# A change to a kernel

A Trainium2 kernel in Tile. Each change is traced through the code before it is run; then its result is given, and at the end why.

## The inputs

From the reference program:

~~~python
D_MODEL = 2048
BATCH = 1
SEQ = 256
DEPTH = 2
HEAD_DIM = 64
N_Q_HEADS = 16
N_KV_HEADS = 4
Q_PER_KV = N_Q_HEADS // N_KV_HEADS
ATTN_WIDTH = N_Q_HEADS * HEAD_DIM
KV_WIDTH = N_KV_HEADS * HEAD_DIM
WINDOW = 128
BLOCK = 128
ROPE_THETA = 10000.0
SGU_GROUPS = 8
SGU_GROUP_DIM = 128
SGU_WIDTH = SGU_GROUPS * SGU_GROUP_DIM
CHUNK = 128
N_BRANCHES = 2
D_FF = ((-(-8 * D_MODEL // 3) + 255) // 256) * 256
IN_WIDTH = ATTN_WIDTH + 2 * KV_WIDTH + 2 * SGU_WIDTH + N_BRANCHES * D_MODEL
EPS = 1e-6
kernel_name = "hybrid_gated_swa_sgu_block"
_drawn_inputs = setup_inputs
def setup_inputs(seed: int = 0) -> dict:
    key = jax.random.key(seed)
    ks = jax.random.split(key, 17)
    D = D_MODEL
    def nrm(k, shape, scale):
        return jax.random.normal(k, shape, jnp.float32) * scale
    return {
        "x": nrm(ks[0], (BATCH, SEQ, D), 1.0),
        "mix_norm": 1.0 + nrm(ks[1], (DEPTH, D), 0.02),
        "w_in": nrm(ks[2], (DEPTH, D, IN_WIDTH), D ** -0.5),
        "q_norm": 1.0 + nrm(ks[3], (DEPTH, HEAD_DIM), 0.02),
        "k_norm": 1.0 + nrm(ks[4], (DEPTH, HEAD_DIM), 0.02),
        "sinks": nrm(ks[5], (DEPTH, N_Q_HEADS), 0.5),
        "sgu_ln_g": 1.0 + nrm(ks[6], (DEPTH, SGU_WIDTH), 0.02),
        "sgu_ln_b": nrm(ks[7], (DEPTH, SGU_WIDTH), 0.02),
        "w_spatial": nrm(ks[8], (DEPTH, SGU_GROUPS, CHUNK, CHUNK), 0.5 * CHUNK ** -0.5),
        "b_spatial": 1.0 + nrm(ks[9], (DEPTH, SGU_GROUPS, CHUNK), 0.02),
        "w_attn_branch": nrm(ks[10], (DEPTH, ATTN_WIDTH, D), ATTN_WIDTH ** -0.5),
        "w_sgu_branch": nrm(ks[11], (DEPTH, SGU_WIDTH, D), SGU_WIDTH ** -0.5),
        "w_out": nrm(ks[12], (DEPTH, D, D), D ** -0.5),
        "ffn_norm": 1.0 + nrm(ks[13], (DEPTH, D), 0.02),
        "w_gate": nrm(ks[14], (DEPTH, D, D_FF), D ** -0.5),
        "w_up": nrm(ks[15], (DEPTH, D, D_FF), D ** -0.5),
        "w_down": nrm(ks[16], (DEPTH, D_FF, D), D_FF ** -0.5),
    }
def setup_inputs(seed=0):
    import zlib
    import numpy as np
    out = dict(_drawn_inputs(seed))
    spreads = {}
    factors = {'mix_norm': 4.044,
     'q_norm': 8.0,
     'k_norm': 8.0,
     'sinks': 197.044,
     'sgu_ln_g': 24.456,
     'sgu_ln_b': 24.146,
     'b_spatial': 5.525,
     'ffn_norm': 10.292}
    for name, (base, spread) in spreads.items():
        noise = np.random.default_rng([zlib.crc32(name.encode()), seed]).standard_normal(out[name].shape)
        drawn = base * np.exp(spread * noise) if base else spread * noise
        out[name] = __import__('jax').numpy.asarray(drawn.astype(out[name].dtype))
    for name, factor in factors.items():
        out[name] = (out[name] * factor).astype(out[name].dtype)
    return out
~~~

## The kernel

This version passes the check below.

~~~python
from contextlib import ExitStack, nullcontext
import concourse.bass as bass
import concourse.tile as tile
from concourse import mybir
from concourse.masks import make_identity
from concourse._compat import with_exitstack
F32 = mybir.dt.float32
F32R = mybir.dt.float32r
AF = mybir.ActivationFunctionType
ALU = mybir.AluOpType
AX = mybir.AxisListType
P = 128
NT = 2
S = P * NT
D = 2048
DEPTH = 2
HD = 64
NQ = 16
NKV = 4
QW = NQ * HD
KVW = NKV * HD
G = 8
SW = G * P
FF = 5632
CW = 512
NCH = D // CW
EPS = 1e-6
B = 32
W_LOAD = 7
ROUNDS = ((0, 4), (4, 8), (8, 11))
WINO = 0
WINO_NORM = 5, 6, 8, 9, 10, 11
WINO_IN = 6, 7, 8, 12, 13, 14
WINO_FIRST = 6, 7, 8, 9, 10, 11
WINO_MIX = 6, 7, 9, 10, 11, 13
WINO_HID = 7, 8, 17, 18, 19, 20
WINO_END = 7, 8, 12, 13, 14, 15
W_SPLIT = 4
W_TWO = 24
SGU_SUMS = 2
W_SUM = 6
W_FIRST, N_FIRST = 3, 10
N_WARM = 8
TT = 1
K_TURN = 7
Q_TURN = 7
Q_FIRST = 17
Q_STEP = 5
LOAD_BY = (2, 4, 5, 5)
FIRST_PART = [[(("kv", 0),), (("q", 0),)] + early + [(("v", 0),), (("v", 1),), (("gate", 1), ("u", 0)), (("u", 1), ("gate", 2)),
                                                  (("gate", 3), ("gate", 4))]
              for early in ([(("q", 1),), (("gate", 0),)], [(("q", 1), ("gate", 0))])]
GELU_A = 0.044715
GELU_C = 0.7978845608028654
@with_exitstack
def hybrid_trunk(ctx: ExitStack, tc: tile.TileContext, x, mix_norm, w_in, q_norm, k_norm, sinks,
                 sgu_ln_g, sgu_ln_b, w_spatial, b_spatial, w_attn_branch, w_sgu_branch, w_out,
                 ffn_norm, w_gate, w_up, w_down, cosine, sine, out):
    nc = tc.nc
    const = ctx.enter_context(tc.tile_pool(name="const", bufs=1))
    lay = ctx.enter_context(tc.tile_pool(name="lay", bufs=1))
    big = ctx.enter_context(tc.tile_pool(name="big", bufs=25))
    wraw = ctx.enter_context(tc.tile_pool(name="wraw", bufs=5))
    wsp = ctx.enter_context(tc.tile_pool(name="wsp", bufs=4))
    tmp = ctx.enter_context(tc.tile_pool(name="tmp", bufs=5))
    turned = ctx.enter_context(tc.tile_pool(name="turned", bufs=TT))
    small = ctx.enter_context(tc.tile_pool(name="small", bufs=4))
    ps_acc = ctx.enter_context(tc.tile_pool(name="ps_acc", bufs=4, space=bass.MemoryType.PSUM))
    ps_tr = ctx.enter_context(tc.tile_pool(name="ps_tr", bufs=2, space=bass.MemoryType.PSUM))
    ps_at = ctx.enter_context(tc.tile_pool(name="ps_at", bufs=2, space=bass.MemoryType.PSUM))
    names = [0]
    def nm(s):
        names[0] += 1
        return f"{s}_{names[0]}"
    def slot(shape, dt=F32, name="s"):
        return big.tile(shape, dt, tag="s4", name=nm(name))
    def temp(shape=(P, CW), name="t"):
        return tmp.tile(list(shape), F32, tag="t2", name=nm(name))
    def tiny(n, name, bufs=None):
        return small.tile([P, n], F32, tag=f"{name}{n}", name=nm(name), bufs=bufs)
    def cols_of(w_ap, n):
        return [w_ap[:, j * CW:(j + 1) * CW] for j in range(n)]
    O_KV, O_U, O_V, O_GATE = QW, QW + 2 * KVW, QW + 2 * KVW + SW, QW + 2 * KVW + 2 * SW
    NF = FF // CW
    class Plan:
        def __init__(self, key, head, body):
            self.key, self.head, self.body = key, head, body
            self.left = len(head) + len(body)
            self.paired = bool(head)
            self.opened, self.acc, self.calls = set(), {}, None
            for e in head + body:
                e["plan"] = self
            for e in body:
                if e["tag"] == "G":
                    self.last_g = e
    raw_no = [0]
    def load_of(w, h, tag="raw"):
        raw_no[0] += 1
        return raw_no[0], w, h, tag
    def half(w, h, tag):
        ld = load_of(w, h)
        return dict(tag=tag, h=h, loads=[ld], src=ld[0])
    def single(key, w):
        return Plan(key, [], [half(w, h, "X") for h in range(w.shape[0] // (2 * P))])
    def pair(key, wa, wb, by_unit=False, last_later=False, two=False):
        head, p3 = [], []
        both = (WINO, WINO + 1) if two else (WINO,)
        for w in both:
            h1, h2 = 2 * w, 2 * w + 1
            l11, l12, l21, l22 = (load_of(m, h, t if w == WINO else "slot")
                                  for m, h, t in ((wa, h1, "k11"), (wb, h1, "k12"), (wa, h2, "k21"), (wb, h2, "k22")))
            k11, k12, k21, k22 = l11[0], l12[0], l21[0], l22[0]
            head.append([dict(tag="P1", loads=[l11, l12], src=k11),
                         dict(tag="P5", loads=[], sums=[(k11, k12, k11)], src=k11),
                         dict(tag="P2", loads=[l21, l22], src=k21),
                         dict(tag="P6", loads=[], sums=[(k11, k22, k11)], src=k11),
                         dict(tag="P7", loads=[], sums=[(k12, k22, k12)], src=k12),
                         dict(tag="P4", loads=[], sums=[(k21, k21, k11)], src=k21)])
            p3.append(dict(tag="P3", loads=[], src=k22))
            for e in head[-1] + p3[-1:]:
                e["unit"], e["done"] = w, w == both[-1]
        head = [e for es in zip(*head) for e in es]
        rest = [h for h in range(wa.shape[0] // (2 * P)) if h // 2 not in both]
        g, u = [half(wa, h, "G") for h in rest], [half(wb, h, "U") for h in rest]
        body = g[:3] + p3 + g[3:] + u
        g[1]["then"] = "open"
        if last_later:
            body = g[:3] + p3 + g[3:4] + u[:2] + g[4:] + u[2:]
        if by_unit:
            body = g[:2] + p3 + u[:2]
            g[0]["then"] = g[1].pop("then")
            for i in range(2, len(rest), 2):
                body += g[i:i + 2] + u[i:i + 2]
        return Plan(key, head, body)
    plans = []
    for l in range(DEPTH):
        wl = w_in[l]
        def of_in(kind, c):
            o = {"kv": O_KV, "q": 0, "v": O_V, "u": O_U, "gate": O_GATE}[kind] + c * CW
            return wl[:, o:o + CW]
        for f in FIRST_PART[l]:
            plans.append((single if len(f) == 1 else pair)(("in", l), *(of_in(*c) for c in f)))
        c_ = cols_of(w_attn_branch[l], NCH)
        plans += [pair(("att", l), c_[j], c_[j + 1]) for j in range(0, NCH, 2)]
        c_ = cols_of(w_sgu_branch[l], NCH)
        plans += [single(("sgu", l), c_[0]), pair(("in", l), of_in("gate", 5), of_in("gate", 6)),
                  pair(("sgu", l), c_[1], c_[2]), single(("in", l), of_in("gate", 7)), single(("sgu", l), c_[3])]
        c_ = cols_of(w_out[l], NCH)
        plans += [pair(("mix", l), c_[j], c_[j + 1], last_later=j == 0) for j in range(0, NCH, 2)]
        for r, (f0, f1) in enumerate(ROUNDS):
            for f in range(f0, f1):
                plans.append(pair(("ffn", l), w_gate[l, :, f * CW:(f + 1) * CW], w_up[l, :, f * CW:(f + 1) * CW], f == 0,
                                  two=r > 0 and f - f0 < 3))
            c_ = cols_of(w_down[l, f0 * CW:f1 * CW, :], NCH)
            plans += [pair(("hid", l, r), c_[j], c_[j + 1], j == 0) for j in range(0, NCH, 2)]
    entries = []
    for p in plans:
        if p.head:
            h, n = p.head, 9 if len(p.head) > 6 else 6 if len(ahead.body) > 5 else 4
            t = [entries.pop() for _ in range(n)][::-1]
            if n == 9:
                order = t[:1] + h[:2] + t[1:3] + h[2:4] + t[3:5] + h[6:8] + h[4:6] + t[5:7] + h[8:10] + t[7:9] + h[10:]
                for i in range(2):
                    h[2 + i]["loads"], h[4 + i]["loads"] = h[4 + i]["loads"], []
            elif n == 6:
                order = [t[0], h[0], t[1], h[1], t[2], t[3], h[3], h[2], t[4], h[4], t[5], h[5]]
            else:
                order = [h[0], t[0], h[1], t[1], h[3], h[2], t[2], h[4], t[3], h[5]]
            if n != 9:
                ahead_of = order[order.index(h[3]) - 1]
                ahead_of["loads"] = ahead_of["loads"] + h[2]["loads"]
                h[2]["loads"] = []
            entries += order
        entries += p.body
        ahead = p
    class Stream:
        def __init__(self):
            self.raws, self.parts = {}, []
            self.asked = self.summed = self.at = 0
            self.behind = None
        def load(self, upto):
            while self.asked < min(upto, len(entries)):
                for key, w, h, tag in entries[self.asked]["loads"]:
                    raw = (slot([P, 2, CW], name="raw") if tag == "slot" else
                           wraw.tile([P, 2, CW], F32, tag=tag, name=nm("raw"), bufs=None if tag == "raw" else 1))
                    src = w[2 * h * P:2 * (h + 1) * P, :].rearrange("(k p) n -> p k n", p=P)
                    if self.raws:
                        self.loaded = nc.sync.dma_start(raw, src)
                    else:
                        for i in range(2):
                            self.loaded = nc.sync.dma_start(raw[:, i:i + 1], src[:, i:i + 1])
                    self.raws[key] = raw
                self.asked += 1
        def add(self, upto):
            while self.summed < min(upto, len(entries)):
                for d, x, y in entries[self.summed].get("sums", ()):
                    with tc.issue_after(self.last.ins):
                        self.last = nc.vector.tensor_tensor(out=self.raws[d], in0=self.raws[x], in1=self.raws[y],
                                                            op=ALU.subtract)
                self.summed += 1
        def split(self, upto):
            while len(self.parts) < min(upto, len(entries)):
                e = entries[len(self.parts)]
                raw = self.raws[e["src"]]
                hi = wsp.tile([P, 2, CW], F32R, tag="hi", name=nm("whi"))
                lo = wsp.tile([P, 2, CW], F32R, tag="lo", name=nm("wlo"))
                one = len(self.parts) < 2
                for i in ([slice(0, 1), slice(1, 2)] if one else [slice(0, 2)]):
                    if not self.parts and i.start == 0:
                        nc.vector.tensor_copy(hi[:, i, :], raw[:, i, :])
                    else:
                        with tc.issue_after(self.behind.ins) if self.behind else nullcontext():
                            self.high = nc.scalar.activation(hi[:, i, :], raw[:, i, :], AF.Copy)
                    self.last = nc.vector.tensor_tensor(out=lo[:, i, :], in0=raw[:, i, :], in1=hi[:, i, :].bitcast(F32),
                                            op=ALU.subtract)
                self.parts.append((hi, lo))
        def next(self):
            self.load(self.at + W_LOAD)
            self.split(self.at + (W_FIRST if self.at < N_FIRST else W_SPLIT))
            self.add(self.at + W_SUM)
            self.at += 1
            return self.parts[self.at - 1]
    stream = Stream()
    steps = []
    slot_no = [0]
    def after(n, fn):
        steps.append((slot_no[0] + n, fn))
    def tick():
        slot_no[0] += 1
        due = [s for s in steps if s[0] <= slot_no[0]]
        steps[:] = [s for s in steps if s[0] > slot_no[0]]
        for _, fn in sorted(due, key=lambda s: s[0]):
            with tc.issue_after(stream.last.ins):
                fn()
    xs = const.tile([P, NT, D], F32, name="xs")
    for c in range(NCH):
        for t in range(NT):
            nc.sync.dma_start(xs[:, t, c * CW:(c + 1) * CW],
                              x[0, t * P:(t + 1) * P, c * CW:(c + 1) * CW])
        stream.load(LOAD_BY[c])
    first_rows = temp((16, P), "first_rows")
    nc.scalar.dma_start(first_rows, mix_norm[0].rearrange("(k p) -> k p", p=P))
    ident = const.tile([P, P], F32, name="ident")
    make_identity(nc, ident)
    warm = temp((P, P), "warm")
    nc.vector.memset(warm, 0.0)
    table = const.tile([P, 1], F32, name="table")
    nc.scalar.activation(table, warm[:, :1], AF.Copy)
    pw_ = ps_at.tile([P, P], F32, tag="at", name="pwarm")
    for i in range(N_WARM):
        nc.tensor.matmul(pw_, warm, warm, start=True, stop=True)
    pf = ps_at.tile([P, CW], F32, tag="at", name="pf")
    nc.tensor.transpose(pf[:, :16], first_rows, ident[:16, :16])
    first_cols = const.tile([P, 16], F32, name="first_cols")
    nc.vector.tensor_copy(first_cols, pf[:, :16])
    neg_half = const.tile([P, 24], F32, name="neg_half")
    nc.gpsimd.memset(neg_half, -0.5)
    held = const.tile([P, 1], F32, name="held")
    hold = nc.gpsimd.tensor_copy(held, xs[:, 1, 2 * CW:2 * CW + 1])
    def later(dst, src):
        with tc.issue_after(hold.ins):
            nc.gpsimd.dma_start(dst, src)
    def bcast(dst, row):
        later(dst, row.unsqueeze(0).to_broadcast([P, row.shape[0]]))
    def rsqrt(dst, src, n):
        nc.gpsimd.tensor_tensor(out=dst, in0=src, in1=neg_half[:, :n], op=ALU.pow)
    units_at = {}
    turn_of = [0]
    debt, odd = [0], [False]
    def block(units, h, t):
        k, tt = 2 * (h % 2), slice(t * P, (t + 1) * P)
        return units[h // 2][0][:, k:k + 2, tt], units[h // 2][1][:, k:k + 2, tt]
    def banks(p, which):
        if which not in p.acc:
            other = p.paired and p.key[0] != "in" and which == "a"
            if other or p.key[0] == "in":
                odd[0] = other and not odd[0]
            pool, tag = (ps_at, "at") if other and odd[0] else (ps_acc, "acc")
            p.acc[which] = [pool.tile([P, CW], F32, tag=tag, name=nm("acc")) for _ in range(NT)]
        return p.acc[which]
    def add_product(p, ps, u, w, low_first=False):
        (uh, ul), (hi, lo) = u, w
        first = id(ps) not in p.opened
        p.opened.add(id(ps))
        for kk in range(2):
            a, b = uh[:, kk, :], ul[:, kk, :]
            for n, part in enumerate((lo, hi) if low_first else (hi, lo)):
                nc.tensor.matmul(ps, a, part[:, kk, :], start=first and kk + n == 0, stop=False, skip_group_check=True)
            nc.tensor.matmul(ps, b, hi[:, kk, :], start=False, stop=kk == 1, skip_group_check=True)
    def step():
        e = entries[stream.at]
        p, tag = e["plan"], e["tag"]
        units = units_at[p.key]
        w = stream.next()
        if tag in "XGU":
            ps = banks(p, "b" if tag == "U" else "a")
            todo = [(ps[t], block(units, e["h"], t)) for t in range(NT)]
        else:
            which, t, form = {"P1": ("a", 1, (0, 0)), "P2": ("a", 0, (1, 0)), "P6": ("a", 1, 1), "P7": ("a", 1, 2),
                              "P4": ("a", 1, (1, 1)), "P5": ("a", 0, 0), "P3": ("b", 0, 3)}[tag]
            todo = [(banks(p, which)[t], tuple(x[:, form] for x in units[e["unit"]][2:]) if isinstance(form, int)
                     else block(units, 2 * e["unit"] + form[0], form[1]))]
        for ps, u in todo:
            add_product(p, ps, u, w, tag in ("P4", "P7"))
        a, b = p.acc.get("a"), p.acc.get("b")
        if not e.get("done", True):
            pass
        elif tag == "P5":
            p.kept = slot([P, 2, CW], name="kept")
            nc.scalar.activation(p.kept[:, 1, :], a[0], AF.Copy)
            stream.behind = nc.scalar.activation(a[0], a[1], AF.Copy)
        elif tag in ("P6", "P7"):
            nc.vector.tensor_tensor(out=p.kept[:, int(tag == "P7"), :], in0=a[1], in1=p.kept[:, 1, :], op=ALU.add)
        if "then" in e:
            for t, ps in enumerate(banks(p, "b")):
                nc.scalar.activation(ps, p.kept[:, t, :], AF.Copy)
                p.opened.add(id(ps))
        p.left -= 1
        if e is getattr(p, "last_g", None):
            p.calls[0](a)
        if p.left == 0 and p.paired:
            p.calls[1](b)
        debt[0] += len(todo)
        if debt[0] >= 2:
            debt[0] -= 2
            if p.left or p.paired:
                tick()
    def run(key):
        p = plans[turn_of[0]]
        turn_of[0] += 1
        assert p.key == key
        return p
    def product(key):
        p = run(key)
        while p.left:
            step()
        return p.acc["a"]
    def product_pair(key, on_a, on_b):
        p = run(key)
        p.calls = (on_a, on_b)
        while p.left:
            step()
    def turn(dst, src, queue):
        box = turned.tile([P, 4, 4, NT, B], F32, tag="box", name=nm("box"))
        iv = src.rearrange("p t (k j c) -> p t k j c", j=4, c=B)
        def blocks(t):
            nc.vector.transpose(box[:, :, :, t, :].rearrange("p j k r -> p k j r"), iv[:, t])
        def gather():
            for j in range(4):
                for i in range(4):
                    q = queue if queue is not None else (nc.sync, nc.gpsimd)[i % 2]
                    q.dma_start(dst[j * B:(j + 1) * B, i], box[i * B:(i + 1) * B, j])
        blocks(0)
        after(1, lambda: (blocks(1), gather()))
    def transposed(units, c, src, cols=None, on_pe=False, wino=None, again=False, queue=nc.gpsimd, late=0):
        uh, ul = units[c] if again else (slot([P, 4, S], F32R, "uh"), slot([P, 4, S], F32R, "ul"))
        def view(ap):
            return ap.rearrange("p k (t i r) -> p (k t) i r", t=NT, r=B)
        def parts(k0, n, src_t):
            if cols is None:
                h, l, s_ = view(uh[:, k0:k0 + n, :]), view(ul[:, k0:k0 + n, :]), src_t(0, n)
                nc.scalar.activation(h, s_, AF.Copy)
                nc.vector.tensor_tensor(out=l, in0=s_, in1=h.bitcast(F32), op=ALU.subtract)
                return
            for k in range(n):
                nc.scalar.activation(view(uh[:, k0 + k:k0 + k + 1, :]), src_t(k, 1), AF.Copy,
                                     scale=cols[:, k0 + k:k0 + k + 1])
            for k in range(n):
                h, l, s_ = view(uh[:, k0 + k:k0 + k + 1, :]), view(ul[:, k0 + k:k0 + k + 1, :]), src_t(k, 1)
                for t in range(NT):
                    nc.vector.scalar_tensor_tensor(out=l[:, t], in0=s_[:, t], scalar=cols[:, k0 + k:k0 + k + 1],
                                                   in1=h[:, t].bitcast(F32), op0=ALU.mult, op1=ALU.subtract)
        if on_pe:
            for b in range(2):
                pt = ps_tr.tile([P, 2, S], F32, tag="tr", name=nm("pt"))
                for kk in range(2):
                    k = 2 * b + kk
                    for t in range(NT):
                        nc.tensor.transpose(pt[:, kk, t * P:(t + 1) * P], src[:, t, k * P:(k + 1) * P], ident)
                parts(2 * b, 2, lambda k, step, pt=pt: view(pt[:, k:k + step, :]))
            units[c] = (uh, ul)
            return
        tt = slot([P, 4, 4, NT, B], name="tt")
        turn(tt, src, queue)
        def blocks_of(k0):
            return lambda k, step: tt[:, :, k0 + k:k0 + k + step].rearrange("p i k t r -> p (k t) i r")
        if not wino:
            def done():
                parts(2, 2, blocks_of(2))
                units[c] = (uh, ul)
            after(6 + late, lambda: parts(0, 2, blocks_of(0)))
            after(7 + late, done)
            return
        flat = {}
        def scaled(k0):
            if k0 == 0:
                flat["a"] = slot([P, 4, S], name="flat")
            for k in range(k0, k0 + 2):
                nc.scalar.activation(view(flat["a"][:, k:k + 1, :]), blocks_of(k)(0, 1), AF.Copy,
                                     scale=1.0 if cols is None else cols[:, k:k + 1])
        def split_(h, l, f):
            nc.scalar.activation(h, f, AF.Copy)
            nc.vector.tensor_tensor(out=l, in0=f, in1=h.bitcast(F32), op=ALU.subtract)
        def whole():
            if not again:
                split_(uh, ul, flat["a"])
                units[c] = (uh, ul)
        def sums(n):
            if n == 0:
                flat["s"] = slot([P, 4, 2, P], name="sums")
            ss = flat["s"]
            a11, a12, a21, a22 = (flat["a"][:, 2 * k:2 * k + 2, t * P:(t + 1) * P] for t in range(NT) for k in range(2))
            for o, x0, x1, op in ((0, a21, a22, ALU.add), (1, ss[:, 0], a11, ALU.subtract),
                                  (2, a11, a21, ALU.subtract), (3, a12, ss[:, 1], ALU.subtract))[2 * n:2 * n + 2]:
                nc.vector.tensor_tensor(out=ss[:, o], in0=x0, in1=x1, op=op)
        def finished():
            sh = slot([P, 4, 2, P], F32R, "sh")
            sl = slot([P, 4, 2, P], F32R, "sl")
            split_(sh, sl, flat["s"])
            units[c] = (uh, ul, sh, sl)
        for n, fn in zip(wino, (lambda: scaled(0), lambda: scaled(2), whole,
                                lambda: sums(0), lambda: sums(1), finished)):
            after(n, fn)
    def summed(units, c, at):
        uh, ul = units[c]
        flat = slot([P, 4, S], name="flat")
        nc.vector.tensor_tensor(out=flat, in0=uh.bitcast(F32), in1=ul.bitcast(F32), op=ALU.add)
        ss = slot([P, 4, 2, P], name="sums")
        a11, a12, a21, a22 = (flat[:, 2 * k:2 * k + 2, t * P:(t + 1) * P] for t in range(NT) for k in range(2))
        def sums(n):
            for o, x0, x1, op in ((0, a21, a22, ALU.add), (1, ss[:, 0], a11, ALU.subtract),
                                  (2, a11, a21, ALU.subtract), (3, a12, ss[:, 1], ALU.subtract))[2 * n:2 * n + 2]:
                nc.vector.tensor_tensor(out=ss[:, o], in0=x0, in1=x1, op=op)
        def finished():
            sh = slot([P, 4, 2, P], F32R, "sh")
            sl = slot([P, 4, 2, P], F32R, "sl")
            nc.scalar.activation(sh, ss, AF.Copy)
            nc.vector.tensor_tensor(out=sl, in0=ss, in1=sh.bitcast(F32), op=ALU.subtract)
            units[c] = (uh, ul, sh, sl)
        after(at[0], lambda: sums(0))
        after(at[1], lambda: sums(1))
        after(at[2], finished)
    class Norm:
        def __init__(self, cols, soon=False):
            self.cols, self.soon = cols, soon
            self.ss = [tiny(NCH, f"ss{t}", 2) for t in range(NT)]
            self.units = [None] * NCH
        def squares(self, c):
            for t in range(NT):
                junk = temp(name="junk")
                nc.scalar.activation(junk, xs[:, t, c * CW:(c + 1) * CW], AF.Square,
                                     accum_out=self.ss[t][:, c:c + 1])
        def unit(self, c, on_pe=False, again=False, queue=nc.gpsimd, late=0):
            transposed(self.units, c, xs[:, :, c * CW:(c + 1) * CW], cols=self.cols[:, 4 * c:4 * c + 4],
                       on_pe=on_pe, again=again, queue=queue, late=late,
                       wino=WINO_FIRST if again else None if c != WINO or on_pe else WINO_IN if self.soon else WINO_NORM)
        def finish(self):
            self.r, self.rh = [], []
            for t in range(NT):
                v = tiny(1, f"var{t}", 2)
                nc.vector.tensor_reduce(out=v, in_=self.ss[t], axis=AX.X, op=ALU.add)
                nc.vector.tensor_scalar(out=v, in0=v, scalar1=1.0 / D, scalar2=EPS, op0=ALU.mult, op1=ALU.add)
                r_ = tiny(1, f"rstd{t}", 2)
                rsqrt(r_, v, 1)
                rh = tiny(1, f"rhalf{t}", 2)
                nc.vector.tensor_scalar(out=rh, in0=r_, scalar1=0.5, scalar2=None, op0=ALU.mult)
                self.r.append(r_)
                self.rh.append(rh)
    norm = Norm(first_cols)
    units_at["in", 0] = norm.units
    norm.unit(0, True)
    stream.split(W_FIRST)
    after(1, lambda: norm.unit(1, True))
    after(3, lambda: norm.unit(2, True))
    after(5, lambda: norm.unit(3, True))
    def squared(c):
        with tc.issue_after(stream.high.ins):
            norm.squares(c)
    for c in range(NCH):
        after(3 + c, lambda c=c: squared(c))
    after(7, lambda: norm.finish())
    after(10, lambda: norm.unit(WINO, again=True))
    mask = const.tile([P, S], F32, name="mask")
    nc.gpsimd.memset(mask, 0.0)
    nc.gpsimd.affine_select(mask[:, :P], mask[:, :P], pattern=[[1, P]], base=0, channel_multiplier=-1,
                            compare_op=ALU.is_gt, fill=-1e30)
    nc.gpsimd.affine_select(mask[:, P:], mask[:, P:], pattern=[[-1, P]], base=0, channel_multiplier=1,
                            compare_op=ALU.is_ge, fill=-1e30)
    cs = const.tile([P, NT, HD // 2], F32, name="cs")
    sn = const.tile([P, NT, HD // 2], F32, name="sn")
    later(cs, cosine.rearrange("(t p) h -> p t h", p=P))
    later(sn, sine.rearrange("(t p) h -> p t h", p=P))
    NB = DEPTH * D // P
    NV = 2 * NB + DEPTH * G
    vrows = const.tile([NV, P], F32, name="vrows")
    def rows():
        later(vrows[:NB, :], mix_norm.rearrange("l (k p) -> (l k) p", p=P))
        later(vrows[NB:2 * NB, :], ffn_norm.rearrange("l (k p) -> (l k) p", p=P))
        later(vrows[2 * NB:, :], b_spatial.rearrange("l g i -> (l g) i"))
    vcols = const.tile([P, NV], F32, name="vcols")
    def mix_cols(l):
        return vcols[:, l * 16:(l + 1) * 16]
    def ffn_cols(l):
        return vcols[:, NB + l * 16:NB + (l + 1) * 16]
    def columns():
        pv = ps_tr.tile([P, CW], F32, tag="tr", name="pv")
        nc.tensor.transpose(pv[:, :NV], vrows, ident[:NV, :NV])
        nc.vector.tensor_copy(vcols, pv[:, :NV])
    after(11, columns)
    H2 = HD // 2
    class Layer:
        def __init__(self, l):
            self.l = l
            self.wr = [None] * 2
            self.gn = lay.tile([P, 2, HD], F32, tag="gn", name=f"gn{l}")
            bcast(self.gn[:, 0, :], q_norm[l])
            bcast(self.gn[:, 1, :], k_norm[l])
            self.snk = lay.tile([P, NQ], F32, tag="snk", name=f"snk{l}")
            bcast(self.snk, sinks[l])
        def fetch(self, i):
            l = self.l
            with tc.issue_after(stream.loaded.ins):
                if i < 2:
                    self.wr[i] = wr_ = temp((P, 4, P), "wsraw")
                    nc.sync.dma_start(wr_, w_spatial[l, 4 * i:4 * i + 4].rearrange("g i j -> i g j"))
                    nc.gpsimd.affine_select(wr_, wr_, pattern=[[0, 4], [-1, P]], base=0, channel_multiplier=1,
                                            compare_op=ALU.is_ge, fill=0.0)
                    return
                dst = slot([P, SW], name="ln")
                nc.sync.dma_start(dst, (sgu_ln_g, sgu_ln_b)[i - 2][l].unsqueeze(0).to_broadcast([P, SW]))
                if i == 2:
                    self.lng = dst
                else:
                    self.lnb = dst
        def tables(self, i):
            l, gn = self.l, self.gn
            if i == 0:
                self.signs()
            ca = lay.tile([P, NT, 2, H2], F32, tag=f"ca{i}", name=f"ca{l}_{i}")
            sa = lay.tile([P, NT, 2, H2], F32, tag=f"sa{i}", name=f"sa{l}_{i}")
            for t in range(NT):
                for hf in range(2):
                    g_same = gn[:, i, hf * H2:(hf + 1) * H2]
                    g_other = gn[:, i, (1 - hf) * H2:(2 - hf) * H2]
                    nc.vector.tensor_tensor(out=ca[:, t, hf, :], in0=cs[:, t, :], in1=g_same, op=ALU.mult)
                    nc.vector.scalar_tensor_tensor(out=sa[:, t, hf, :], in0=sn[:, t, :],
                                                   scalar=-1.0 if hf == 0 else 1.0, in1=g_other,
                                                   op0=ALU.mult, op1=ALU.mult)
            self.rope.append((ca, sa))
        def signs(self):
            l, gn = self.l, self.gn
            self.nsnk = lay.tile([P, NQ], F32, tag="nsnk", name=f"nsnk{l}")
            nc.vector.tensor_scalar(out=self.nsnk, in0=self.snk, scalar1=-1.0, scalar2=None, op0=ALU.mult)
            nc.vector.tensor_scalar(out=gn[:, 0, :], in0=gn[:, 0, :], scalar1=HD ** -0.5, scalar2=None, op0=ALU.mult)
            self.rope = []
        def spatial(self):
            self.wsT = slot([P, G, P], name="wsT")
            for b in range(2):
                pw = ps_tr.tile([P, 4, P], F32, tag="tr", name=nm("pw"))
                for g in range(4):
                    nc.tensor.transpose(pw[:, g, :], self.wr[b][:, g, :], ident)
                nc.vector.tensor_copy(self.wsT[:, 4 * b:4 * b + 4, :], pw)
    layer = [None] * DEPTH
    def prepare(l):
        layer[l] = pl = Layer(l)
        after(5, lambda: pl.tables(0))
        after(6, lambda: pl.tables(1))
    def fetch_large(pl):
        for n, i in ((13, 2), (17, 3), (21, 0), (25, 1)):
            after(n, lambda i=i: pl.fetch(i))
        after(34, pl.spatial)
    class Attention:
        def __init__(self, pl):
            self.pl = pl
            self.qT = [None] * 2
            self.att = [None] * 2
            self.attT = [None] * 2
            self.live = {}
        def rotate(self, src, n, rope, outs):
            ca, sa = rope
            v3 = src.rearrange("p t (n d) -> p t n d", d=HD)
            sq = slot([P, NT, n, HD], name="sq")
            rq = tiny(NT * n, "rq")
            def norms():
                nc.scalar.activation(sq.rearrange("p t n d -> p t (n d)"), src, AF.Square)
                ssq = tiny(NT * n, "ssq")
                nc.vector.tensor_reduce(out=ssq, in_=sq.rearrange("p t n d -> p (t n) d"), axis=AX.X, op=ALU.add)
                nc.vector.tensor_scalar(out=ssq, in0=ssq, scalar1=1.0 / HD, scalar2=EPS, op0=ALU.mult, op1=ALU.add)
                rsqrt(rq, ssq, NT * n)
            def scaled():
                nc.vector.tensor_tensor(
                    out=v3, in0=v3, op=ALU.mult,
                    in1=rq.rearrange("p (t n) -> p t n", n=n).unsqueeze(3).to_broadcast([P, NT, n, HD]))
            def swapped():
                for hf in range(2):
                    nc.vector.tensor_tensor(
                        out=sq[:, :, :, hf * H2:(hf + 1) * H2], in0=v3[:, :, :, (1 - hf) * H2:(2 - hf) * H2],
                        in1=sa[:, :, hf, :].unsqueeze(2).to_broadcast([P, NT, n, H2]), op=ALU.mult)
            def straight():
                nc.vector.tensor_tensor(
                    out=v3, in0=v3, op=ALU.mult,
                    in1=ca.rearrange("p t a h -> p t (a h)").unsqueeze(2).to_broadcast([P, NT, n, HD]))
            def joined():
                for o in (outs or [v3]):
                    nc.vector.tensor_tensor(out=o, in0=v3, in1=sq, op=ALU.add)
            for i, step in enumerate((norms, scaled, swapped, straight, joined)):
                after(1 + i, step)
        def keys(self, kv):
            self.kv = kv
            kd = slot([P, NT, NKV, 2, HD], name="kd")
            self.rotate(kv[:, :, :KVW], NKV, self.pl.rope[1], [kd[:, :, :, j, :] for j in range(2)])
            self.kT = slot([P, 4, NKV, NT, B], name="kT")
            after(K_TURN, lambda: turn(self.kT, kd.rearrange("p t n a d -> p t (n a d)"), nc.sync))
        def queries(self, c, q):
            self.rotate(q, NQ // 2, self.pl.rope[0], None)
            self.qT[c] = slot([P, 4, S], name="qT")
            self.att[c] = slot([P, NT, CW], name="att")
            after(Q_TURN, lambda: self.turn_queries(c, q))
            n = Q_FIRST + (4 * Q_STEP - 8) * c
            for t in range(NT):
                for g in (2 * c, 2 * c + 1):
                    after(n, lambda t=t, g=g: self.scores(t, g))
                    n += Q_STEP
            after(n + 6, lambda: transposed(self.attT, c, self.att[c], queue=nc.sync))
        def turn_queries(self, c, q):
            tt = slot([P, 4, 4, NT, B], name="tt")
            def ordered(k):
                nc.scalar.activation(self.qT[c][:, k:k + 2].rearrange("p k (t i r) -> p (k t) i r", t=NT, r=B),
                                     tt[:, :, k:k + 2].rearrange("p i k t r -> p (k t) i r"), AF.Copy)
            turn(tt, q, nc.sync)
            after(5, lambda: ordered(0))
            after(6, lambda: ordered(2))
        def scores(self, t, g):
            nk = P * (t + 1)
            mk = mask[:, P:] if t == 0 else mask
            snk, nsnk = self.pl.snk, self.pl.nsnk
            pr = slot([P, 2, 2, S], name="pr")
            for j in range(2):
                pscore = ps_at.tile([P, 2, S], F32, tag="at", name=nm("psc"))
                for i in range(2):
                    pair = 2 * g + i
                    nc.tensor.matmul(pscore[:, i, :nk],
                                     self.qT[pair // 4][j * HD:(j + 1) * HD, pair % 4, t * P:(t + 1) * P],
                                     self.kT[j * HD:(j + 1) * HD, :, g, :t + 1, :].rearrange("p i t r -> p t i r"),
                                     start=True, stop=True)
                nc.vector.tensor_tensor(out=pr[:, :, j, :nk], in0=pscore[:, :, :nk],
                                        in1=mk.unsqueeze(1).to_broadcast([P, 2, nk]), op=ALU.add)
            pr4 = pr.rearrange("p i j k -> p (i j) k")
            mx = tiny(4, "mx")
            nc.vector.tensor_reduce(out=mx, in_=pr4[:, :, :nk], axis=AX.X, op=ALU.max)
            nm_ = tiny(4, "negm")
            nc.vector.scalar_tensor_tensor(out=nm_, in0=mx, scalar=-1.0, in1=nsnk[:, 4 * g:4 * g + 4],
                                           op0=ALU.mult, op1=ALU.min)
            es = tiny(4, "es")
            nc.vector.tensor_tensor(out=es, in0=nm_, in1=snk[:, 4 * g:4 * g + 4], op=ALU.add)
            nc.scalar.activation(es, es, AF.Exp)
            den = tiny(4, "den")
            for h in range(4):
                nc.scalar.activation(pr4[:, h, :nk], pr4[:, h, :nk], AF.Exp, bias=nm_[:, h:h + 1],
                                     accum_out=den[:, h:h + 1])
            nc.vector.tensor_tensor(out=den, in0=den, in1=es, op=ALU.add)
            rd = tiny(4, "rd")
            nc.vector.reciprocal(out=rd, in_=den)
            after(5, lambda: self.weights(t, g, pr4, rd))
        def weights(self, t, g, pr4, rd):
            pT = []
            for kb in range(t + 1):
                pt = ps_tr.tile([P, 4, P], F32, tag="tr", name=nm("ppt"))
                for h in range(4):
                    nc.tensor.transpose(pt[:, h, :], pr4[:, h, kb * P:(kb + 1) * P], ident)
                pT_ = temp((P, 4, P), "pT")
                nc.scalar.activation(pT_, pt, AF.Copy)
                pT.append(pT_)
            after(3, lambda: self.values(t, g, pT, rd))
        def values(self, t, g, pT, rd):
            po = ps_at.tile([P, 4, HD], F32, tag="at", name=nm("po"))
            for h in range(4):
                for kb in range(t + 1):
                    nc.tensor.matmul(po[:, h, :], pT[kb][:, h, :],
                                     self.kv[:, kb, KVW + g * HD:KVW + (g + 1) * HD],
                                     start=kb == 0, stop=kb == t)
            o = (g % 2) * 256
            nc.vector.tensor_tensor(out=self.att[g // 2][:, t, o:o + 256].rearrange("p (h d) -> p h d", d=HD),
                                    in0=po, in1=rd.unsqueeze(2).to_broadcast([P, 4, HD]), op=ALU.mult)
    class Spatial:
        def __init__(self, pl, nrm):
            self.pl, self.nrm = pl, nrm
            self.vt, self.sguT = [None] * 2, [None] * 2
        def half(self, ps, name):
            dst = slot([P, NT, CW], name=name)
            for t in range(NT):
                nc.scalar.activation(dst[:, t, :], ps[t], AF.Copy, scale=self.nrm.rh[t])
            return dst
        def gelu(self, dst, t):
            xh = dst[:, t, :]
            sq = temp(name="sq")
            nc.scalar.activation(sq, xh, AF.Square, scale=2.0)
            nc.vector.scalar_tensor_tensor(out=sq, in0=sq, scalar=1.0 / GELU_A, in1=xh,
                                           op0=ALU.add, op1=ALU.mult)
            nc.scalar.activation(sq, sq, AF.Tanh, scale=2.0 * GELU_C * GELU_A)
            nc.vector.scalar_tensor_tensor(out=xh, in0=sq, scalar=1.0, in1=xh, op0=ALU.add, op1=ALU.mult)
        def v(self, c, ps):
            self.vt[c] = vt = self.half(ps, "v")
            for t in range(NT):
                after(1 + t, lambda t=t: self.gelu(vt, t))
                after(4 + 3 * t, lambda t=t: self.center(c, t))
        def center(self, c, t):
            vt = self.vt[c]
            st = tiny(4 * 6, "bst")
            mv = tiny(4 * 2, "mv")
            for g in range(4):
                nc.vector.bn_stats(out=st[:, 6 * g:6 * g + 6], in_=vt[:, t, g * P:(g + 1) * P])
                nc.vector.bn_aggr(out=mv[:, 2 * g:2 * g + 2], in_=st[:, 6 * g:6 * g + 6])
            mv2 = mv.rearrange("p (g a) -> p g a", a=2)
            ve = tiny(4, "ve")
            nc.vector.tensor_scalar(out=ve, in0=mv2[:, :, 1], scalar1=EPS, scalar2=None, op0=ALU.add)
            rv = tiny(4, "rv")
            rsqrt(rv, ve, 4)
            after(1, lambda: self.scaled(c, t, mv, rv))
        def scaled(self, c, t, mv, rv):
            vt = self.vt[c]
            for g in range(4):
                nc.vector.tensor_scalar(out=vt[:, t, g * P:(g + 1) * P], in0=vt[:, t, g * P:(g + 1) * P],
                                        scalar1=mv[:, 2 * g:2 * g + 1], scalar2=rv[:, g:g + 1],
                                        op0=ALU.subtract, op1=ALU.mult)
            after(1, lambda: self.shifted(c, t))
        def shifted(self, c, t):
            vt = self.vt[c]
            sl = slice(c * CW, (c + 1) * CW)
            nc.vector.tensor_tensor(out=vt[:, t, :], in0=vt[:, t, :], in1=self.pl.lng[:, sl], op=ALU.mult)
            nc.vector.tensor_tensor(out=vt[:, t, :], in0=vt[:, t, :], in1=self.pl.lnb[:, sl], op=ALU.add)
        def u(self, c, ps):
            ut = self.half(ps, "u")
            for t in range(NT):
                after(1 + t, lambda t=t: self.gelu(ut, t))
            for b in range(2):
                after(12 + 3 * b, lambda b=b: self.mix(c, b, ut))
            after(24, lambda: transposed(self.sguT, c, ut, queue=nc.sync))
        def mix(self, c, b, ut):
            pg = ps_at.tile([P, 2, NT, P], F32, tag="at", name=nm("psg"))
            for i in range(2):
                g = 4 * c + 2 * b + i
                o = (2 * b + i) * P
                nc.tensor.matmul(pg[:, i], self.pl.wsT[:, g, :], self.vt[c][:, :, o:o + P], start=True, stop=True)
            for i in range(2):
                g = 4 * c + 2 * b + i
                o = (2 * b + i) * P
                u = ut[:, :, o:o + P]
                bc = 2 * NB + G * self.pl.l + g
                nc.vector.scalar_tensor_tensor(out=u, in0=pg[:, i], scalar=vcols[:, bc:bc + 1], in1=u,
                                               op0=ALU.add, op1=ALU.mult)
    def residual(key, nxt=None, scale=1.0, store=False):
        def chunk(j, sums):
            for t in range(NT):
                n = 2 if store and j == NCH - 1 else 1
                w = CW // n
                for i in range(n):
                    sl = slice(j * CW + i * w, j * CW + (i + 1) * w)
                    nc.vector.scalar_tensor_tensor(out=xs[:, t, sl], in0=sums[t][:, i * w:(i + 1) * w], scalar=scale,
                                                   in1=xs[:, t, sl], op0=ALU.mult, op1=ALU.add)
                    if store:
                        eng = nc.sync if i == 0 else nc.scalar
                        eng.dma_start(out[0, t * P:(t + 1) * P, sl], xs[:, t, sl])
            if nxt is not None:
                last = j == NCH - 1 and not nxt.soon
                after(1 if last else 2, lambda: nxt.unit(j, j > 0 and nxt.soon, queue=None if last or j == WINO and not nxt.soon else nc.gpsimd,
                                                         late=-2 if last else 0))
                after(3, lambda: nxt.squares(j))
                if j == NCH - 1:
                    after(4, lambda: nxt.finish())
                    if not nxt.soon:
                        after(W_TWO, lambda: nxt.unit(WINO + 1, again=True))
        for j in range(0, NCH, 2):
            product_pair(key, lambda sums: chunk(j, sums), lambda sums: chunk(j + 1, sums))
        return nxt
    prepare(0)
    rows()
    for l in range(DEPTH):
        gates = {}
        att, spa = Attention(layer[l]), Spatial(layer[l], norm)
        units_at["att", l], units_at["sgu", l] = att.attT, spa.sguT
        fetch_large(layer[l])
        def taken(kind, c):
            def by(ps):
                if kind in ("v", "u"):
                    (spa.v if kind == "v" else spa.u)(c, ps)
                    return
                dst = slot([P, NT, CW], name=kind)
                for t in range(NT):
                    nc.scalar.activation(dst[:, t, :], ps[t], AF.Tanh if kind == "gate" else AF.Copy,
                                         scale=(norm.rh if kind == "gate" else norm.r)[t])
                if kind == "gate":
                    gates[c] = dst
                else:
                    att.keys(dst) if kind == "kv" else att.queries(c, dst)
            return by
        def projected(*chunks):
            if len(chunks) == 2:
                product_pair(("in", l), taken(*chunks[0]), taken(*chunks[1]))
            else:
                taken(*chunks[0])(product(("in", l)))
                tick()
        for chunks in FIRST_PART[l]:
            if chunks == FIRST_PART[l][-1]:
                after(1, lambda: summed(att.attT, WINO, (1, 2, 4)))
            projected(*chunks)
        def gated(j, ps):
            ga = gates[j]
            for t in range(NT):
                nc.vector.scalar_tensor_tensor(out=ga[:, t, :], in0=ga[:, t, :], scalar=1.0, in1=ps[t],
                                               op0=ALU.add, op1=ALU.mult)
        for j in range(0, NCH, 2):
            product_pair(("att", l), lambda ps: gated(j, ps), lambda ps: gated(j + 1, ps))
        mT = units_at["mix", l] = [None] * NCH
        nxt = Norm(ffn_cols(l))
        units_at["ffn", l] = nxt.units
        def merged(j, ps):
            ga, gb = gates[j], gates[NCH + j]
            for t in range(NT):
                nc.vector.scalar_tensor_tensor(out=gb[:, t, :], in0=gb[:, t, :], scalar=1.0, in1=ps[t],
                                               op0=ALU.add, op1=ALU.mult)
                nc.vector.tensor_tensor(out=ga[:, t, :], in0=ga[:, t, :], in1=gb[:, t, :], op=ALU.add)
            after(2 + 2 * (j == NCH - 1), lambda j=j, ga=ga: transposed(mT, j, ga, on_pe=j == NCH - 1,
                                                                   wino=WINO_MIX if j == WINO else None,
                                                                   late=3 if j == NCH - 2 else 0))
        merged(0, product(("sgu", l)))
        tick()
        after(SGU_SUMS, lambda: summed(spa.sguT, WINO, (1, 2, 4)))
        projected(("gate", 5), ("gate", 6))
        product_pair(("sgu", l), lambda ps: merged(1, ps), lambda ps: merged(2, ps))
        projected(("gate", 7))
        merged(3, product(("sgu", l)))
        tick()
        norm = residual(("mix", l), nxt, scale=0.5)
        if l + 1 < DEPTH:
            after(28, lambda: prepare(l + 1))
        def hidden(hT, c):
            hid = slot([P, NT, CW], name="hid")
            def on_gate(g):
                for t in range(NT):
                    nc.scalar.activation(hid[:, t, :], g[t], AF.Silu, scale=norm.r[t])
            def on_up(up):
                for t in range(NT):
                    nc.vector.scalar_tensor_tensor(out=hid[:, t, :], in0=up[t], scalar=norm.r[t], in1=hid[:, t, :],
                                                   op0=ALU.mult, op1=ALU.mult)
                pe, soon = c == len(hT) - 1 == 2, c == 3
                after(3 if pe else 1 if soon else 2,
                      lambda: transposed(hT, c, hid, on_pe=pe, wino=None if c != WINO else WINO_HID if len(hT) == 4 else WINO_END,
                                         queue=None if soon else nc.gpsimd, late=-2 if soon else 0))
            product_pair(("ffn", l), on_gate, on_up)
        for r, (f0, f1) in enumerate(ROUNDS):
            hT = units_at["hid", l, r] = [None] * (f1 - f0)
            for f in range(f0, f1):
                hidden(hT, f - f0)
            if f1 < NF:
                residual(("hid", l, r))
            elif l + 1 < DEPTH:
                norm = Norm(mix_cols(l + 1), True)
                units_at["in", l + 1] = norm.units
                residual(("hid", l, r), norm)
            else:
                residual(("hid", l, r), store=True)
_INS = ['x', 'mix_norm', 'w_in', 'q_norm', 'k_norm', 'sinks', 'sgu_ln_g', 'sgu_ln_b', 'w_spatial', 'b_spatial',
        'w_attn_branch', 'w_sgu_branch', 'w_out', 'ffn_norm', 'w_gate', 'w_up', 'w_down']
_OUTS = [((1, S, D), 'float32')]
def kernel(**inputs):
    import numpy as _np
    import concourse.bacc as _bacc
    import concourse.tile as _tile
    from concourse import mybir as _mybir
    from concourse.bass_utils import run_bass_kernel_spmd as _run
    nc = _bacc.Bacc("TRN2", target_bir_lowering=False, num_devices=1)
    arrays, args = {}, []
    def give(name, a):
        arrays[f"in_{name}_dram"] = a
        args.append(nc.dram_tensor(f"in_{name}_dram", a.shape, _mybir.dt.from_np(a.dtype), kind="ExternalInput").ap())
    for name in _INS:
        give(name, _np.ascontiguousarray(inputs[name]))
    pos = _np.arange(S, dtype=_np.float32)
    freq = _np.power(_np.float32(10000.0), -_np.arange(0, HD, 2, dtype=_np.float32) / _np.float32(HD)).astype(_np.float32)
    ang = pos[:, None] * freq[None, :]
    give("cosine", _np.cos(ang).astype(_np.float32))
    give("sine", _np.sin(ang).astype(_np.float32))
    for i, (shape, dtype) in enumerate(_OUTS):
        dt = _mybir.dt.from_np(_np.dtype(dtype))
        args.append(nc.dram_tensor(f"out_{i}_dram", shape, dt, kind="ExternalOutput").ap())
    with _tile.TileContext(nc, schedule_with_timeline_sim=True) as tc, tc.manual_schedule(engines={_mybir.EngineType.PE}):
        hybrid_trunk(tc, *args)
    r = _run(nc, [arrays], core_ids=[0])
    return r.results[0]["out_0_dram"]
~~~

## The check

Each version is built for the chip and then run in the instruction-level simulator with its race detector on. The run must end, and the outputs must be finite and agree with the reference within bounds. A version can fail by a data race, a semaphore race, a deadlock, NaN or inf, wrong values, a read of memory that it has not written, or a refusal by the build. The simulator fills memory that was never written with NaN and refuses most reads of bytes that still belong to an earlier tile. Tile gives a tile its slot at its first write; tiles of one tag take their slots in the order in which the code first writes them, while other ready work may be reordered; a deadlock over slots is found when the kernel is built. The race detector takes semaphore waits and drains, with what follows from them, as order. Queue order serves between TensorE's matmuls and transposes, except in the row-tile case below; on another engine it does not order a compute instruction's write after an earlier compute instruction's read, whatever the distance. It also counts as data races, when nothing orders them, two engines on one PSUM bank and 32-partition quadrant, reads included; two matmuls from different row tiles of one tiling mode into one bank and quadrant; and two Pool instructions in which different Q7 cores both read or both write the same 16 partitions, the cores being counted from each operand's start partition. A wait on an engine's compute instruction covers its earlier compute instructions. Most reads of SBUF or PSUM bytes last written under another tensor's name are refused, padding included.

## Change 1, to the kernel above

~~~diff
--- before.py
+++ after.py
@@ -37,7 +37,7 @@
 WINO_END = 7, 8, 12, 13, 14, 15
 W_SPLIT = 4
 W_TWO = 24
-SGU_SUMS = 2
+SGU_SUMS = 5
 W_SUM = 6
 W_FIRST, N_FIRST = 3, 10
 N_WARM = 8
@@ -86,7 +86,7 @@
         def __init__(self, key, head, body):
             self.key, self.head, self.body = key, head, body
             self.left = len(head) + len(body)
-            self.paired = bool(head)
+            self.paired, self.first = bool(head), False
             self.opened, self.acc, self.calls = set(), {}, None
             for e in head + body:
                 e["plan"] = self
@@ -142,8 +142,9 @@
             plans.append((single if len(f) == 1 else pair)(("in", l), *(of_in(*c) for c in f)))
         c_ = cols_of(w_attn_branch[l], NCH)
         plans += [pair(("att", l), c_[j], c_[j + 1]) for j in range(0, NCH, 2)]
+        plans[-2].first = True
         c_ = cols_of(w_sgu_branch[l], NCH)
-        plans += [single(("sgu", l), c_[0]), pair(("in", l), of_in("gate", 5), of_in("gate", 6)),
+        plans += [pair(("in", l), of_in("gate", 5), of_in("gate", 6)), single(("sgu", l), c_[0]),
                   pair(("sgu", l), c_[1], c_[2]), single(("in", l), of_in("gate", 7)), single(("sgu", l), c_[3])]
         c_ = cols_of(w_out[l], NCH)
         plans += [pair(("mix", l), c_[j], c_[j + 1], last_later=j == 0) for j in range(0, NCH, 2)]
@@ -166,6 +167,8 @@
                 order = [t[0], h[0], t[1], h[1], t[2], t[3], h[3], h[2], t[4], h[4], t[5], h[5]]
             else:
                 order = [h[0], t[0], h[1], t[1], h[3], h[2], t[2], h[4], t[3], h[5]]
+                if ahead.paired:
+                    order = [t[0], h[0], t[1], h[1], t[2], h[3], h[2], h[4], t[3], h[5]]
             if n != 9:
                 ahead_of = order[order.index(h[3]) - 1]
                 ahead_of["loads"] = ahead_of["loads"] + h[2]["loads"]
@@ -272,7 +275,7 @@
         return units[h // 2][0][:, k:k + 2, tt], units[h // 2][1][:, k:k + 2, tt]
     def banks(p, which):
         if which not in p.acc:
-            other = p.paired and p.key[0] != "in" and which == "a"
+            other = p.paired and p.key[0] != "in" and which == "a" and not p.first
             if other or p.key[0] == "in":
                 odd[0] = other and not odd[0]
             pool, tag = (ps_at, "at") if other and odd[0] else (ps_acc, "acc")
@@ -735,7 +738,7 @@
                 after(1 + t, lambda t=t: self.gelu(ut, t))
             for b in range(2):
                 after(12 + 3 * b, lambda b=b: self.mix(c, b, ut))
-            after(24, lambda: transposed(self.sguT, c, ut, queue=nc.sync))
+            after(30 - 4 * c, lambda: transposed(self.sguT, c, ut, queue=nc.sync))
         def mix(self, c, b, ut):
             pg = ps_at.tile([P, 2, NT, P], F32, tag="at", name=nm("psg"))
             for i in range(2):
@@ -823,10 +826,10 @@
             after(2 + 2 * (j == NCH - 1), lambda j=j, ga=ga: transposed(mT, j, ga, on_pe=j == NCH - 1,
                                                                    wino=WINO_MIX if j == WINO else None,
                                                                    late=3 if j == NCH - 2 else 0))
+        after(SGU_SUMS, lambda: summed(spa.sguT, WINO, (1, 2, 4)))
+        projected(("gate", 5), ("gate", 6))
         merged(0, product(("sgu", l)))
         tick()
-        after(SGU_SUMS, lambda: summed(spa.sguT, WINO, (1, 2, 4)))
-        projected(("gate", 5), ("gate", 6))
         product_pair(("sgu", l), lambda ps: merged(1, ps), lambda ps: merged(2, ps))
         projected(("gate", 7))
         merged(3, product(("sgu", l)))
~~~

### Trace

1. Hunks in order.
- `SGU_SUMS` 2→5: tick at which `summed(spa.sguT, WINO, ...)` is traced.
- `Plan.first`, default False.
- `plans[-2].first = True` marks the first att pair; the gate 5/6 pair moves ahead of `single(("sgu", l), c_[0])`.
- New interleave `order` for `n == 4` when `ahead.paired`; touches `wraw` tags `k11`..`k22` (bufs 1).
- `banks`: a `first` plan takes its "a" tiles from `ps_acc` (tag `acc`, 4 slots); later plans change parity between `acc` and `at` (2 slots).
- `sguT[c]` transposition at 30−4c instead of 24; `ut` stays longer in tag `s4` (25 slots).
- Main loop reordered to match; `summed` registered before the gate pair.

2. Plan order against `run`'s assert. Calls after the first part: att, att, in, sgu, sgu, in, sgu. The list gives the same sequence. `plans[-2]` right after two att pairs are appended is the first att pair. The assert holds.

3. Which plan meets the new order. An att pair has 1024/256 = 4 halves, `rest = [2, 3]`, body g2, g3, P3, u2, u3, length 5, so its successor gets n = 4. The new branch applies to att pair 2 and to the gate pair. The sgu pair follows a single (body 4, unpaired) and keeps the old order. Down pairs of round 3 have body 9, n = 6.
With t = g3, P3, u2, u3 and h = P1, P5, P2, P6, P7, P4 the order is g3, P1', P3, P5', u2, P6', P2', P7', u3, P4'. `ahead_of` P6' is u2, which carries the loads of k21', k22'.
Does the k22' write block the earlier P3? Local indices: g3 0, P3 2, u2 4. The load is traced once `at + 7 > 4`, at at = −2. The split of P3 needs `at + 4 > 2`, at = −1. The DMA is traced first, but into a new tile; it waits for the release of old k22, whose last reader is that split. The split uses `wsp` slots freed by earlier entries and raws loaded earlier on `nc.sync`, so no cycle forms. The sum `(k11, k22, k11)` of P6' (index 5) is added at at = 0, with `issue_after(self.last)`, after that split on VectorE.

4. In-place sums against splits. A sum at index i is traced at at = i−5, a split at at = i−3, and `split` precedes `add` in `next`. The P5' sum (index 3, at −2) overwrites k11, which the P1' split (index 1) reads at −2, earlier in the same call. The P6' sum (at 0) follows the P5' split (at 0). The P4' sum (index 9, at 4) overwrites k21 after the P2' split (at 3). P7' follows P6', P2' follows P5', so `kept` and `a[0]` are built in the passing sequence. The earlier plan's "open" sits on g3, still ahead of P3. Values are unchanged.

5. PSUM slots. Labels: A = gate 3/4 pair, B, C = att pairs, D = gate 5/6, E = sgu single, F = sgu pair. `odd` is False after A's "b".
- B.a: `acc`, odd unchanged; opened in A's tail with A.a, which is released at A's last g (t[1]); P1 needs one slot, and A.a 2 + B.a 2 = 4. A.b opened at g[1], though: A.a 2 + A.b 2 fill all four when P1' arrives at order position 1. Body of A: g0 g1 g2 P3 g3 g4 g5 u0..u5; the popped six are u0..u5, so A.a is already released. Corrected count: A.b 2 + B.a 2 = 4.
- B.b opens at g3, after A ends: 4. C.a: `other` True, odd True, `at`.
- C.b: `acc`, B.a freed at g3, B.b ending before C's body. D.a (`acc`) arrives at P1', directly after C's g3: C.b 2 + D.a 2 = 4.
- D.b opens after C ends. E.a opens after D ends; F.a goes to `at` (odd reset by D).
- Gate 7, last sgu single: sequential. Mix pair 1: odd True after the gate-7 reset, `at`, as in the passing version, so later parity is the same.
C.a holds both `at` slots from B's g3+1 to C's g3; D.a is in `acc`. The remaining `at` users are `scores`, `values`, `mix`, taken next.

6. Tick timing. Let T be `slot_no` at the end of the u1/gate2 pair. There `u(1)` is called at `last_g`, with six u steps of body left, interleaved with five head steps: debt 2 (the g itself) + 12 + 5 = 19, so about 10 ticks later gives T. So `u(1)` is at T−10, its mixes at T+2, T+5, and its transposition at T+16. A pair's body plus next head spans 12.5 + 3 ≈ 15–16 ticks, so `u(0)`, called at the end of the previous pair, is at about T−15.5; its transposition is at about T+14.5.
A runs to about T+15.5. `transposed` without `wino` sets `units[c]` 7 ticks later: `sguT[0]` at about T+22, `sguT[1]` at T+23.
B's run: g2 plus the ten ordered entries: debt 2 + (2+1+1+1+2+1+1+1+2) = 14 through u3, 7 ticks, ending about T+22.5. C's run: P4', g2, then the same, 15 debt, ending about T+30. Mixes finished at T+5, long before C.a takes `at` near T+18.

7. `summed` reads `uh, ul = units[c]` at about T+35, after both units exist; `finished` sets the 4-tuple at about T+39. D's remainder: P4', body 12 full steps plus P3, 26 debt, 13 ticks, ending about T+43. E's body of 4 is wholly popped, order P1F, X0, P5F, ...; P5F needs `units[0][2:]` at about T+44, five ticks after `finished`. A short tuple would break the trace; this margin excludes it. `merged(0)` reads `gates[4]`, and `merged(1)`, `merged(2)` read gates 5, 6, all set by then.

8. Attention against `at`. With queries(1) at slot Q, the last `scores` is at Q+17+12+15 = Q+44, `values` at Q+52, `attT[1]` transposition at Q+55. B's head needs `attT[0]` only, B's g2 needs `attT[1]` at T+15.5, unchanged from the passing version; the last `values` precedes it by ten ticks, so C.a meets no attention tile in `at`.

9. `mT` timing. `merged(0)` now comes about 15.5 ticks later, at E's end (about T+50). `mT[0]` with `WINO_MIX` is finished 2+13 ticks later, about T+65. After E: tick, F body with no following head (about 5, T+56), gate 7 single (8 steps, 7 ticks, T+63; no tick after since `projected` ticks once, T+64). The last single is popped into mix pair 1's head: P1 at once needs `mT[0]`, set by `whole` at 2+9 = T+61, met. P5 follows after P1 and X0, at about T+65, and needs `finished`. Exact count from `merged(0)` at slot M: E's last step t[3] does not tick (`p.left` 0, unpaired), leaving its debt reduced. Debt parity: each pair totals an even number (head 6, P3 1 makes 7 + 2k, odd). F's remainder: P4, g2, g3, P3, u2, u3 = 10 debt, 5 ticks; with `tick()` M+6. Gate 7: 7 ticks + 1 = M+14. The transposition fires at M+2, so `finished` at M+15, `whole` at M+11. Then P1 (1) and X0 (2) give at least one tick, M+15, before P5 is stepped. The margin is zero but met.

10. Space. `ut` tiles live 2–6 ticks longer and `gates[5]`, `gates[6]` appear before `merged(0)` ends `gates[4]`; the `s4` total cannot be formed exactly by hand, and a shortage there would be a build deadlock.

11. Weighing. No certain fault appears. Possible ones, in rank: an `s4` slot deadlock; a trace failure if the count of step 9 is one off. The riskiest new access is P5 of mix pair 1 reading `mT[0][2:]`, closed by `WINO_MIX`'s last entry 13 after `after(2, ...)`, landing on the tick after X0. The forecast is a pass.

Verdict before the run: it passes the check (chance of passing: 66 in 100).

### Result

The version deadlocked.

~~~text
DeadlockException: Deadlock detected!
Tile raw_2658_13508 (needed by I-13509, InstDMACopy from kernel.py::191) is waiting for a slot of tag 'k12' of pool 'wraw' (bufs=1); all of that tag's slots are held by raw_2618_13289.
Tile raw_2657_13506 (needed by I-13507, InstDMACopy from kernel.py::191) is waiting for a slot of tag 'k11' of pool 'wraw' (bufs=1); all of that tag's slots are held by raw_2617_13287.
Tile raw_2666_13555 (needed by I-13556, InstDMACopy from kernel.py::191) is waiting for a slot of tag 'k21' of pool 'wraw' (bufs=1); all of that tag's slots are held by raw_2627_13356.
Tile raw_2667_13557 (needed by I-13558, InstDMACopy from kernel.py::191) is waiting for a slot of tag 'k22' of pool 'wraw' (bufs=1); all of that tag's slots are held by raw_2628_13358.
Tile raw_2686_13647 (needed by I-13648, InstDMACopy from kernel.py::191) is waiting for a slot of tag 'raw' of pool 'wraw' (bufs=5); all of that tag's slots are held by raw_2645_13444, raw_2651_13472, raw_2654_13493, raw_2665_13553, raw_2680_13621.
Tile kept_2650_13469 (needed by I-13470, InstActivation from kernel.py::313) is waiting for a slot of tag 's4' of pool 'big' (bufs=25); all of that tag's slots are held by gate_2228_11443, gate_2406_12263, gate_2554_12989, gate_2589_13158, gate_2625_13351, sh_2090_10755, sh_2579_13113, sl_2091_10756, sl_2580_13114, tt_2615_13284, tt_2633_13373, uh_2015_10362, uh_2038_10479, uh_2062_10604, uh_2083_10713, uh_2430_12373, uh_2544_12933, uh_2613_13282, ul_2016_10363, ul_2039_10480, ul_2063_10605, ul_2084_10714, ul_2431_12374, ul_2545_12934, ul_2614_13283.
If the tiles on a line above must be live at the same time, raise bufs= for their tag or give some of them another tag.
  line 890, in kernel: with _tile.TileContext(nc, schedule_with_timeline_sim=True) as tc, tc.manual_schedule(engines={_mybir.EngineType.PE}):
~~~

## Trying a fix

Step 10 left `s4` uncounted. `kept_2650` needs a 26th slot of 25. The holders are norm units 10, gates 5, `attT` 6, `uh_2613`, `ul_2614`, `tt_2615` and `tt_2633`. With slot 0 at the start of layer 1's gate1/u0 pair, `u(0)` runs at 14 and `u(1)` at 21. `after(30 - 4 * c, ...)` therefore turns at 44 and 47. `sguT[0]` writes its halves at 50 and would release `tt_2615` at 51; the second att pair's P5 asks for `kept_2650` between them. Later splits wait for `stream.behind`, and that tick for `stream.last`: a cycle, with the `wraw` lines as consequences. Both `uh`/`ul` pairs must be first written after that pair's P4, at slot 54, last reads `attT[0]`'s `uh`/`ul`. Delaying keeps the change's intent.

~~~diff
--- before.py
+++ after.py
@@ -739,5 +739,5 @@
             for b in range(2):
                 after(12 + 3 * b, lambda b=b: self.mix(c, b, ut))
-            after(30 - 4 * c, lambda: transposed(self.sguT, c, ut, queue=nc.sync))
+            after(35 - 4 * c, lambda: transposed(self.sguT, c, ut, queue=nc.sync))
         def mix(self, c, b, ut):
             pg = ps_at.tile([P, 2, NT, P], F32, tag="at", name=nm("psg"))
~~~

In layer 1 the halves of `sguT[0]` move to 55 and 56, those of `sguT[1]` to 58 and 59; layer 0 is one tick later. At `kept` the count is 24, since each waiting `ut` or `tt` takes one slot. The gate pair's `kept` sees 21. `summed` fires near 66, so `units[0]` exists. The two turns stay at least three ticks apart for the single `box`. A later fault hidden by this deadlock is the main risk; a pass is likely. Chance of passing: 82 in 100.

The patched version passed the check.

The run confirms that the deadlock is gone; the patched version was not run on a chip. The patch cures the fault, moves only the two turns and keeps the change. It gives up five ticks between them and `summed`. "must be first written after that pair's P4" is false: releasing `tt_2615` before `kept` is written would do, as in the passing kernel.

## Why change 1 failed

The rule comes from the message: tiles live together cannot outnumber `bufs`. It deadlocks where the waiting write holds back the reader that would release a slot. In the passing kernel `after(24, ...)` kept the turns seven ticks apart, so the first `tt` was released before the second was written, and `kept` met 24 tiles and took the last slot. The shortage is real.

On a chip. The build stops while the instructions are being ordered, so no program exists and nothing reaches a chip.

The trace in hindsight. Step 10 says "the `s4` total cannot be formed exactly by hand". It could be formed. Gates 0–4, `norm.units` (kept alive by the later gate products) and `attT` give 21 fixed tiles during the att pairs, leaving four slots. `transposed` shows each turn holding `tt` from its first tick, when `gather` writes it, to its seventh, and adding `uh`, `ul` at the sixth.

Step 10 looked at `ut` and `gates[5]`, `gates[6]`; none is among the holders.

Step 6 put the turns at T+14.5 and T+16. In the second layer the recount gives T+13 and T+16: `u(0)` comes at T−17, not T−15.5, while `u(1)` is at T−10 as traced. It also gave B's run debt 14, leaving out B's own P4; the count is 15. For the turns it checked only when units become ready, not the overlap.

Step 9 says "each pair totals an even number". That is false: its own bracket gives 7 + 2k, which is odd.

Step 11's second fault, the `mT[0]` margin of step 9, has the same lines in the patched version, which builds and passes.

To carry over. When a change moves steps that allocate from a shared tag, by their `after` delays or by the order of the entries, list that tag's live tiles tick by tick over the window where the moved steps overlap. Compare the peak with `bufs`, and check whether the releasing reader is chained, by `issue_after` as here or in any other way, behind the waiting write.
